# A change to a kernel

A Trainium2 kernel in raw Bass. Each change is traced through the code before it is run; then its result is given, and at the end why.

## The inputs

From the reference program:

~~~python
D_MODEL = 1024
BATCH = 1
SEQ = 512
DEPTH = 2
N_BRANCHES = 4
BRANCH_WIDTH = D_MODEL // 2
D_FF = 2816
ROPE_THETA = 10000.0
NORM_EPS = 1e-6
M2_HEAD_DIM = 64
M2_HEADS = BRANCH_WIDTH // M2_HEAD_DIM
M2_GROUPS = 2
M2_STATE = 64
M2_CONV = 4
M2_CHUNK = 128
M2_CONV_DIM = BRANCH_WIDTH + 2 * M2_GROUPS * M2_STATE
M2_IN = BRANCH_WIDTH + M2_CONV_DIM + M2_HEADS
S5_GROUP = 16
S5_GROUPS = BRANCH_WIDTH // S5_GROUP
S5_STATE = 64
S5_IN = BRANCH_WIDTH
DSA_HEAD_DIM = 64
DSA_HEADS = BRANCH_WIDTH // DSA_HEAD_DIM
DSA_IDX_HEADS = 4
DSA_IDX_DIM = 64
DSA_TOPK = 256
DSA_QBLOCK = 128
DSA_IN = 3 * BRANCH_WIDTH + DSA_IDX_HEADS * DSA_IDX_DIM + DSA_IDX_DIM + DSA_IDX_HEADS
HG_HEADS = 4
HG_KDIM = 128
HG_VDIM = BRANCH_WIDTH // HG_HEADS
HG_CHUNK = 32
HG_IN = 2 * HG_HEADS * HG_KDIM + 2 * BRANCH_WIDTH
D_IN = M2_IN + S5_IN + DSA_IN + HG_IN
IN_SPLITS = [M2_IN, M2_IN + S5_IN, M2_IN + S5_IN + DSA_IN]
kernel_name = "hybrid_gated_ssd_s5_dsa_hgrn2_macaron"
~~~

The reference program's inputs, by name, type and shape:

~~~text
x: float32 [1, 512, 1024]
positions: int32 [1, 512]
ffn1_norm: float32 [2, 1024]
ffn1_w1: float32 [2, 1024, 2816]
ffn1_w3: float32 [2, 1024, 2816]
ffn1_w2: float32 [2, 2816, 1024]
mix_norm: float32 [2, 1024]
w_in: float32 [2, 1024, 5708]
w_gate: float32 [2, 1024, 4096]
w_branch: float32 [2, 4, 512, 1024]
w_out: float32 [2, 1024, 1024]
m2_conv_w: float32 [2, 4, 768]
m2_conv_b: float32 [2, 768]
m2_dt_bias: float32 [2, 8]
m2_a_log: float32 [2, 8]
m2_d: float32 [2, 8]
m2_norm: float32 [2, 512]
s5_lam_re: float32 [2, 32, 64]
s5_lam_im: float32 [2, 32, 64]
s5_b_re: float32 [2, 32, 64, 16]
s5_b_im: float32 [2, 32, 64, 16]
s5_c_re: float32 [2, 32, 16, 64]
s5_c_im: float32 [2, 32, 16, 64]
s5_d: float32 [2, 512]
s5_log_dt: float32 [2, 32]
s5_w_glu: float32 [2, 512, 1024]
dsa_q_norm: float32 [2, 64]
dsa_k_norm: float32 [2, 64]
hg_gamma: float32 [2, 512]
hg_norm: float32 [2, 512]
ffn2_norm: float32 [2, 1024]
ffn2_w1: float32 [2, 1024, 2816]
ffn2_w3: float32 [2, 1024, 2816]
ffn2_w2: float32 [2, 2816, 1024]
~~~

## The kernel

This version passes the check below. Parts that the changes do not touch are left out, as marked.

~~~python
import math
import numpy as np
import concourse.bass as bass
from concourse import mybir
from contextlib import ExitStack
DEPTH, SEQ, DM, DFF = 2, 512, 1024, 2816
BW = DM // 2
P = 128
KT = DM // P
NB = SEQ // P
BT = BW // P
EPS = 1e-6
# ... lines 13 to 27 left out
TURN = {g: i for i, g in enumerate(ORDER)}
# ... lines 29 to 31 left out
LOTS_BY_PAIR = (1, 1, 1, 1) + (1, 1, 1, 1) + (2, 1, 1, 1) + (1, 1, 2, 1)
CONVS_BY_PAIR = {10: (0,), 11: (1,), 12: (2, 3), 13: (4,), 14: (5,)}
PICKS_BY_PAIR = (2, 2, 2, 2, 2, 2, 2, 2, 1, 1, 0, 0, 0, 0, 0, 0)
def script():
    def lots(*kinds):
        return [("lot", k, i) for k, n in kinds for i in range(n)]
    def take(fill, n):
        out = []
        while fill and (n > 0 or fill[0][0] == "merge"):
            n -= fill[0][0] != "merge"
            out.append(fill.pop(0))
        return out
    def weave(steps, fill):
        out, total, used = [], sum(step[0] != "merge" for step in fill), 0
        for i, step in enumerate(steps):
            upto = (i + 1) * total // len(steps)
            out += [step] + take(fill, upto - used)
            used = upto
        return out
    def merges(g, a=0, b=KT // 2):
        return [step for pair in range(a, b)
                for step in (("gate", g, 2 * pair), ("gate", g, 2 * pair + 1), ("branch", g, pair), ("merge", g, pair))]
    def topk(b, first, to):
# ... lines 55 to 63 stand in the diff
    fill = merges(1) + lots(("xbc", 6), ("z", 4))
    s += take(fill, 2) + [("att_start",), ("m2_dt",)] + topk(1, 4, 6) + take(fill, 2)
    picks = topk(1, 6, 8) + topk(2, 0, 8) + topk(3, 0, 8)
    late = []
    for u in range(PAIRS):
        some, picks = picks[:PICKS_BY_PAIR[u]], picks[PICKS_BY_PAIR[u]:]
        s += [("att", u)] + late + some + [("m2_conv", i) for i in CONVS_BY_PAIR.get(u, ())]
        step = take(fill, LOTS_BY_PAIR[u])
        late = [x for x in step if x[0] == "merge"]
        s += [x for x in step if x[0] != "merge"]
# ... lines 74 to 80 left out
    s += [("lot", "hf", 2), ("m2_square",), ("lot", "hf", 3), ("hg_init",), ("hg_gates", 0, 0), ("lot", "hq", 0), ("m2_norm",), ("lot", "hq", 1)]
    s += [("hg_gates", 0, 1), ("m2_end",), ("lot", "hq", 2), ("lot", "hq", 3), ("hg_start",), ("hg_gates", 0, 2)]
    fill = [("lot", "hg", 0), ("pair", "hv", 2)] + [("lot", "hg", i) for i in (1, 2, 3)] + merges(0)
# ... lines 84 to 94 left out
def mix_lots():
    lots = []
    for step in SCRIPT:
        if step[0] == "lot":
            lots.append(step[1:])
        elif step[0] == "pair":
            lots += [(step[1], step[2]), (step[1], step[2] + 1)]
        elif step[0] == "quad":
            lots += [(step[1], i) for i in range(4)]
        elif step[0] in ("glu", "out"):
            lots.append(step)
        elif step[0] in ("gate", "branch"):
            lots.append((step[0] + str(step[1]), step[2]))
# ... lines 108 to 112 left out
def outputs_of(kind):
    return 2 if kind == "glu" or kind.startswith("branch") else 1
# ... lines 115 to 119 left out
for _i, (_kind, _j) in enumerate(MIX):
# ... lines 121 to 132 left out
CON_SIZES = dict(ident=128, upper=512, blk=128, hgmask=128, hgreset=512, tvec=64, cnz=64, eye16=16,
# ... lines 134 to 141 left out
TILE = SEQ * 4
X_AT, H_AT, RING_AT = 0, 8, 24
MERGED_AT, YHL_AT, ARENA_AT = 48, 56, 64
CON_OFF = 97 * TILE + 96
def trunk(nc, x_in, positions, w_lots, par_in, s5_in, con_in, gamma_in, out, s5_taps, s5_ud, s5_wd):
    f32, f32r, i32, u32 = mybir.dt.float32, mybir.dt.float32r, mybir.dt.int32, mybir.dt.uint32
    ALU, ACT, AX = mybir.AluOpType, mybir.ActivationFunctionType, mybir.AxisListType
    MUL, ADD, SUB = ALU.mult, ALU.add, ALU.subtract
    AFT = ACT
    ctx = ExitStack()
    with ctx:
        def at(name, shape, dt, tile, byte=0):
            return nc.alloc_sbuf_tensor_at(name, shape, dt, offset=BASE + tile * TILE + byte)
# ... lines 155 to 172 left out
        roundc = at("roundc", [P, 1], f32, 0, tail + 704 + 2 * TILE)
# ... lines 174 to 177 left out
        rope_sin = at("rope_sin", [P, SEQ], f32, 0, tail + 96 + TILE)
        def C(name, a=0, b=None):
            k = CON_AT[name]
            return con[:, k + a:k + (CON_SIZES[name] if b is None else b)]
# ... lines 182 to 186 left out
        ident, ones = C("ident"), C("upper", P, 2 * P)
        small = at("small", [P, NB, 12], f32, 0, tail + 96 + 2 * TILE)
        small_t = at("small_t", [P, SEQ], f32, ARENA_AT + 31)
        m2_dt = at("m2_dt", [P, 3, NB, 8], f32, 0, tail + 288 + 2 * TILE)
        m2_ea = at("m2_ea", [P, 8], f32, 0, tail + 672 + 2 * TILE)
        A, M, Y = ARENA_AT, MERGED_AT, YHL_AT
        g_hi = at("g_hi", [P, 8, SEQ], f32r, M)
        g_lo = at("g_lo", [P, 8, SEQ], f32r, Y)
# ... lines 195 to 206 left out
        extra = -(-(tail + 704 + 2 * TILE + 32) // 32) * 32
        ones_r = at("ones_r", [P, P], f32r, 0, extra + 8 * TILE)
        s5_ca = at("s5_ca", [P, 2, 16, S5_Q + 1, 16], f32, A + 4)
        s5_pre = at("s5_pre", [P, 2, 4, 16, 32], f32, A + 13)
        s5_z = [at("s5_z%d" % i, [P, 2, 8, 32, 2], f32, t) for i, t in enumerate((M + 6, Y + 6, A + 13, A + 15))]
# ... lines 212 to 217 left out
        s5_bc = at("s5_bc", [P, 4, 16, 16], f32, 0, extra)
        s5_bp = at("s5_bp", [P, 2, 16, 32], f32, 0, extra + 2 * TILE)
        s5_bbp = at("s5_bbp", [P, 2, 16, 32], f32, 0, extra + 4 * TILE)
        s5_bb = at("s5_bb", [P, 2, 16, 16], f32, 0, extra + 6 * TILE)
        s5_tap = at("s5_tap", [P, 4, 2 * P], f32, 0, extra)
        s5_s = at("s5_s", [P, 2, S5_TILES, S5_CH + 1], f32, 0, extra)
        s5_uc = at("s5_uc", [P, 4, S5_Q, S5_CH], f32, A)
        s5_u = at("s5_u", [P, 32, S5_CH], f32, A + 27)
        s5_w = [[at("s5_w_re0", [P, 8, 64, 2], f32, M + 6), at("s5_w_re1", [P, 8, 64, 2], f32, 0, extra + 6 * TILE)],
                [at("s5_w_im%d" % e, [P, 8, 64, 2], f32, A + 17 + 2 * e) for e in range(2)]]
        s5_pr = at("s5_pr", [P, 4, 2 * SEQ], f32, M)
        s5_t = at("s5_t", [P, 32, P], f32, Y)
# ... lines 230 to 234 left out
        glu_y = [at("glu_y%d" % i, [P, SEQ], f32, A + t) for i, t in enumerate((3, 12))]
        da_mb = at("da_mb", [P, 1280], f32, A)
        da_st = at("da_st", [P, 32, 4], f32, A + 2, TILE // 2)
        da_m8 = at("da_m8", [P, 8], f32, A + 2, TILE // 2 + 512)
        da_p = at("da_p", [P, 4, SEQ], f32, A + 4)
        da_pt = at("da_pt", [P, 2, SEQ], f32, A + 8)
        da_qk = at("da_qk", [P, 8, SEQ], f32, A + 13)
        da_v = at("da_v", [P, NB, BW], f32, A + 21)
        da_qi = at("da_qi", [P, 2, SEQ], f32, A + 25)
# ... lines 244 to 252 stand in the diff
        m2_xdt = at("m2_xdt", [P, NB, BW], f32, A)
        m2_e = [at("m2_e%d" % i, [P, 1280], f32, A + (4, 4, 13, 13)[i], 5120 * (i % 2)) for i in range(4)]
        m2_dp = at("m2_dp", [P, NB, 64], f32, A + 3)
        acs_t = at("acs_t", [P, SEQ], f32r, A + 9)
        acs_r = at("acs_r", [P, SEQ], f32r, A + 23)
        acs_p = at("acs_p", [P, SEQ], f32, A + 24)
        acs_sel = at("acs_sel", [P, 8], f32r, 0, extra + 7 * TILE)
        m2_rs = at("m2_rs", [P, SEQ], f32, A + 9)
        m2_xc = [at("m2_xc%d" % i, [P, SEQ], f32, 0, extra + (4 + i) * TILE) for i in range(3)] \
            + [at("m2_xc%d" % (3 + i), [P, SEQ], f32, A + t) for i, t in enumerate((25, 26, 12))]
        m2_z = at("m2_z", [P, 4, SEQ], f32, 0, extra)
# ... lines 264 to 266 left out
        m2_t = [at("m2_t%d" % i, [P, SEQ], f32, A + t) for i, t in enumerate((31, 32, 23, 24))]
# ... lines 268 to 272 left out
        hlb = at("hlb", [P, 2, 4], f32, 0, extra + 7 * TILE + 32)
        hdec = at("hdec", [P, 2, NCH], f32, 0, extra + 7 * TILE + 64)
        hst = at("hst", [P, 2, 2, NB], f32, 0, extra + 7 * TILE + 192)
# ... lines 276 to 284 left out
        banks = nc.alloc_psum_tensor("bank", [P, 8, SEQ], f32)
        bank = [banks[:, i] for i in range(8)]
        STREAM = """raw_in0 raw_in1 raw_in2 raw_in3 hi_done lo_done out_done free0 free1 free2 free3 par_in sq_done
            sq_used sum_hi_done sum_lo_done sq_sums rstd_ready h_hi_done h_done silu_done gated_done g_hi_done g_done""".split()
        MIXED = """normed_ready h_step mg_hi_done mg_done s5_in s5_step s5_args s5_powers s5_phase s5_rot
            s5_aj s5_ca_ready s5_mag_ready s5_gen s5_tap_psum s5_tap_done s5_tap_d s5_tap_out s5_w_turned s5_w_out s5_w_in
            s5_u_out s5_u_in s5_bu s5_bu_used s5_state s5_taps_in s5_y s5_y2_act s5_y2_dve s5_back s5_y_used m2_zs
            gel_hi_done gel_done glu_y_done y_hi_done y_done small_psum small_done merge_used da_sq da_low da_ms
            da_ln da_rms da_shifted da_rope da_rot_done da_rel da_relu da_score da_logit da_max da_exp da_rec da_prob
# ... lines 294 to 299 left out
        S = {}
# ... lines 301 to 330 left out
        def split_hi(act, n0, it=0, taken=False):
# ... lines 332 to 337 left out
            act.activation(w_hi[:, s], raw[:, s], AFT.Copy).then_inc(S["hi_done"], 1)
        def split_lo(eng, n0, it=0):
# ... lines 340 to 343 left out
            eng.tensor_tensor(w_lo[:, s], raw[:, s], w_hi[:, s].bitcast(f32), SUB).then_inc(S["lo_done"], 1)
# ... lines 345 to 370 left out
        def _(pe):
# ... lines 372 to 422 left out
            def ffn(which, nb):
                n, g0 = nb, G(which)
                for th, J in enumerate(THIRDS):
# ... lines 426 to 535 left out
            def lot(kind, i):
                n = LOT_AT[(kind, i)]
                gemm_h(n, ready=("h_done", H(2 * KT)) if n == MIX0 + 4 else None)
            def out(i):
# ... lines 540 to 542 left out
                elif i > 1:
# ... lines 544 to 548 left out
            def glu(i):
                n = LOT_AT[("glu", i)]
# ... lines 551 to 553 left out
            def turn_small():
                wait_taken(pe, out_at("ks", 0))
                for b in range(NB):
                    m = pe.transpose(bank[7][:, 16 * b:16 * b + 12], small_t[64:76, P * b:P * (b + 1)],
                                     C("ident")[64:76, 64:76])
                m.then_inc(S["small_psum"], 1)
            def gate(g, i):
                gemm_h(LOT_AT[("gate%d" % g, i)])
            def branch(g, pair):
                n, ready = LOT_AT[("branch%d" % g, pair)], None
# ... lines 564 to 579 left out
            def s5_out(phase):
# ... lines 581 to 600 left out
            def s5_back():
                for f in range(2):
# ... lines 603 to 609 left out
                    m.then_inc(S["s5_back"], 1)
            def s5_end():
                pass
            def merge(g, pair):
                pass
            def glu_mul(i):
# ... lines 616 to 622 stand in the diff
            def da_rope(g, a, b):
                pass
            def da_norm(g):
                if g == 0:
                    pe.wait_ge(S["da_relu"], 12)
# ... lines 628 to 636 stand in the diff
                    wait_taken(pe, out_at("ks", 0))
                    wait_taken(pe, out_at("qi", 1))
                else:
                    pe.wait_ge(S["da_relu"], 4 * (b - 1))
                for hh in range(4):
                    r = slice(64 * (hh % 2), 64 * (hh % 2) + 64)
# ... lines 643 to 656 left out
            def turn(u, e):
# ... lines 658 to 664 left out
                elif v:
# ... lines 666 to 706 left out
            def m2_acs(phase):
# ... lines 708 to 712 left out
                else:
                    pe.wait_ge(S["m2_acs_sum"], 1)
                    pe.wait_ge(S["m2_acs_hi"], 2)
                    for b in range(NB):
                        m = pe.transpose(bank[5][:, 8 * b:8 * b + 8], acs_p[0:8, P * b:P * (b + 1)],
                                         C("ident")[0:8, 0:8])
                    m.then_inc(S["m2_acs_turn"], 1)
            def m2_prep(phase):
# ... lines 721 to 733 left out
                for j in ((0,), (1,), (2, 3))[phase - 3]:
                    at_ = P * 2 if j == 3 else 0
                    for g in range(2):
# ... lines 737 to 739 left out
                        elif j < 3:
# ... lines 741 to 743 left out
            def decays(h):
# ... lines 745 to 747 left out
                elif h == 1:
# ... lines 749 to 756 left out
            def m2_pair(p):
# ... lines 758 to 760 left out
                elif p >= 2:
# ... lines 762 to 824 left out
                m.then_inc(S["hg_op"], 1)
            def hg_norm(h):
                pe.wait_ge(S["hg_o"], NB * (h + 1))
                for j in range(NB):
                    m = pe.transpose(bank[7][:, P * j:P * (j + 1)], he[:, h % 2, 1, P * j:P * (j + 1)], ident)
                m.then_inc(S["hg_turn"], 1)
# ... lines 831 to 837 stand in the diff
                         m2_dt=m2_dt_, m2_silu=m2_silu, m2_acs=m2_acs, m2_lead=m2_lead, m2_pair=m2_pair,
                         m2_norm=m2_norm, m2_end=m2_end, hg_start=hg_start, hg_gates=hg_gates, hg_head=hg_head,
                         hg_norm=hg_norm, hg_end=hg_end, hg_scale=hg_scale, hg_init=hg_init,
                         m2_square=m2_square)
            def mixing():
                for step in SCRIPT:
                    STEPS[step[0]](*step[1:])
# ... lines 845 to 853 left out
        def _(sp):
            upper, freq = CON_AT["blk"], CON_AT["invfreq"]
# ... lines 856 to 877 left out
            for layer in range(DEPTH):
# ... lines 879 to 963 left out
                sp.wait_ge(S["da_rope"], 4)
# ... lines 965 to 987 left out
        def _(pool):
# ... lines 989 to 998 left out
            def s5_matrices():
# ... lines 1000 to 1002 left out
                pool.tensor_tensor(s5_mag[:, :, :], s5_k[:, 12].unsqueeze(2).broadcast_to(wide),
                                   C("cnz").unsqueeze(1).broadcast_to(wide), MUL).then_inc(S["s5_mag_ready"], 1)
                for out, b, w in ((s5_bbp, s5_bp, 32), (s5_bb, s5_bc, 16)):
                    qre, qim = (s5_k[:, i].unsqueeze(2).broadcast_to([P, 16, w]) for i in (19, 20))
                    s5_products(out[:, 0], b[:, 0], qre, b[:, 1], qim, SUB)
                    s5_products(out[:, 1], b[:, 1], qre, b[:, 0], qim, ADD)
                for t in range(4):
# ... lines 1010 to 1014 left out
                    s5_products(s5_ca[:, 1, r], cre, an, cim, ar, SUB)
                pool.sem_inc(S["s5_ca_ready"], 1)
                for b in range(4):
# ... lines 1018 to 1023 left out
                    s5_products(pre[1], bim, ar, bre, an, SUB)
                pool.memset(s5_tap[:, :, 0:P], 0.0).then_inc(S["s5_gen"], 1)
            def mixing():
                pool.wait_ge(S["lo_done"], LOT(MIX0 + 4))
                for step in SCRIPT:
                    if step[0] == "lot":
                        after(*step[1:])
                    elif step[0] == "pair":
                        after(step[1], step[2])
                        after(step[1], step[2] + 1)
                    elif step[0] == "quad":
                        pool.wait_ge(S["lo_done"], LOT(LOT_AT[step[1:]] + 5))
                        for i in range(1, 4):
                            after(step[1], i)
# ... lines 1038 to 1047 stand in the diff
            for layer in range(DEPTH):
                OUT.layer = layer
                s5_matrices()
                mixing()
                if layer < DEPTH - 1:
                    pool.wait_ge(S["g_done"], G(1) + 1)
# ... lines 1054 to 1056 left out
        def _(act):
# ... lines 1058 to 1060 left out
            def tile_of(r, i, t):
# ... lines 1062 to 1064 left out
                act.activation(h_hi[:, i], x[:, i], AFT.Copy, scale=PC(GAIN[r], i)).then_inc(S["h_hi_done"], 1)
# ... lines 1066 to 1072 left out
            def rstd_of(r):
                if R(r):
                    act.wait_ge(S["sq_used"], KT * (R(r) + 1))
                    act.activation(sum_hi[:, :], sq_sum[:, :], AFT.Copy).then_inc(S["sum_hi_done"], 1)
# ... lines 1077 to 1080 left out
            def ffn(which, nb):
# ... lines 1082 to 1088 left out
                for th, J in enumerate(THIRDS):
                    def up(it, ahead=False):
                        for q in range(2):
# ... lines 1092 to 1100 left out
                            act.activation(g_hi[:, it * 2 + q], gated[:, q], AFT.Copy).then_inc(S["g_hi_done"], 1)
# ... lines 1102 to 1126 left out
            def trig():
                act.wait_ge(S["p_ang"], 2)
                act.activation(rope_sin[:, :], ang[:, 0], AFT.Sin, scale=C("sign", 0, 1)).then_inc(S["p_trig"], 1)
# ... lines 1130 to 1133 left out
            def s5_prepare(phase):
# ... lines 1135 to 1138 left out
                elif phase == 1:
# ... lines 1140 to 1145 left out
                elif phase == 2:
# ... lines 1147 to 1151 left out
                elif phase == 4:
                    act.wait_ge(S["s5_tap_psum"], 1)
                    act.wait_ge(S["s5_gen"], 1)
                    act.activation(s5_tap[:, :, P:2 * P], bank[4][:, :].rearrange("p (a b) -> p a b", b=P), AFT.Copy) \
                       .then_inc(S["s5_tap_done"], 1)
            def evac(dst, n, func=AFT.Copy, **kw):
# ... lines 1158 to 1162 left out
            def split_y(g, i, src, scale=1.0):
                if TURN[g]:
                    wait_out(act, out_at("branch%d" % ORDER[TURN[g] - 1], KT // 2 - 1, 1))
                act.activation(y_hi[:, i], src, AFT.Copy, scale=scale).then_inc(S["y_hi_done"], 1)
            def pair(kind, i):
                n, dst = LOT_AT[(kind, i)], da_v if kind == "v" else hv
                for half in range(2):
# ... lines 1170 to 1172 left out
                    act.activation(dst[:, 2 * half:2 * half + 2, P * i:P * (i + 2)], src, AFT.Copy) \
# ... lines 1174 to 1176 left out
            def lot(kind, i):
                n = LOT_AT[(kind, i)]
                if kind == "ks":
# ... lines 1180 to 1182 left out
                    act.activation(small_t[64:76, :], src[64:76, :], AFT.Copy)
                    act.activation(da_ki[0:64, :], src[0:64, :], AFT.Copy)
                    act.activation(da_ki[64:128, :], src[0:64, :], AFT.Copy).then_inc(S["free%d" % (t % 4)], 1)
                    split_hi(act, n + 4)
                elif kind in ("q", "k"):
# ... lines 1188 to 1190 left out
                elif kind == "qi":
                    evac(da_qi[:, i], n)
                elif kind == "xbc":
# ... lines 1194 to 1196 left out
                elif kind == "z":
                    evac(m2_z[:, i], n)
                elif kind == "hf":
# ... lines 1200 to 1202 left out
                elif kind == "hq":
# ... lines 1204 to 1206 left out
                elif kind == "hg":
# ... lines 1208 to 1211 left out
            def out_start(phase):
                for i in (range(KT - 2), range(KT - 2, KT))[phase]:
                    act.wait_ge(S["merge_used"], KT * (len(ORDER) - 1) + i + 1)
                    act.activation(mg_hi[:, i], merged[:, i], AFT.Copy).then_inc(S["mg_hi_done"], 1)
            def turn_small():
                act.wait_ge(S["small_psum"], 1)
                src = bank[7][:, 0:64].rearrange("p (b m) -> p b m", m=16)[:, :, 0:12]
                act.activation(small[:, :, :], src, AFT.Copy).then_inc(S["small_done"], 1)
            def gate(g, i):
                n = LOT_AT[("gate%d" % g, i)]
# ... lines 1222 to 1229 left out
            def branch(g, pair):
                split_hi(act, LOT_AT[("branch%d" % g, pair)] + 4)
            def merge(g, pair):
                pass
            def quad(kind, i):
                n = LOT_AT[(kind, i)]
                rstd_of(1)
                for k in range(KT):
# ... lines 1238 to 1244 left out
                    act.activation(h_hi[:, k], normed[:, k % 2], AFT.Copy).then_inc(S["h_hi_done"], 1)
# ... lines 1246 to 1249 left out
            def s5_out(phase):
                if phase:
                    for f in range(2):
                        act.wait_ge(S["s5_y"], f + 1)
                        act.activation(y_columns(f, 0), y_bank(f, 0), AFT.Copy).then_inc(S["s5_y2_act"], 1)
            def s5_back():
                pass
            def s5_end():
                for i in range(4):
                    f, a = i % 2, i // 2
                    act.wait_ge(S["s5_back"], f + 1)
# ... lines 1261 to 1266 left out
                    act.activation(gel_hi[:, i], gel[:, i % 2], AFT.Copy).then_inc(S["gel_hi_done"], 1)
            def glu(i):
                n = LOT_AT[("glu", i)]
                t = OUT[n] + 1
                wait_out(act, t)
                if i >= 2:
                    act.wait_ge(S["glu_y_done"], i - 1)
                act.activation(glu_th[:, i % 2], bank[t % 4][:, :], AFT.Tanh, scale=0.5).then_inc(S["free%d" % (t % 4)], 1)
                split_hi(act, n + 4)
            def glu_mul(i):
                pass
# ... lines 1278 to 1289 stand in the diff
                wait_taken(act, out_at("qk"[g], 3))
                for j in range(4):
                    act.activation(da_t[g][:, j], da_qk[:, 4 * g + j], AFT.Square).then_inc(S["da_sq"], 1)
            def da_rope(g, a, b):
                pass
            def da_norm(g):
                for j in range(4):
                    act.wait_ge(S["da_ms"], 4 * g + j + 1)
                    act.activation(da_t[g][:, j], bank[4 + j][:, :], AFT.Ln, scale=1.0 / 64, bias=epsc[:, :]) \
                       .then_inc(S["da_ln"], 1)
                for j in range(4):
                    act.wait_ge(S["da_ln"], 4 * g + j + 1)
                    act.activation(da_t[g][:, j], da_t[g][:, j], AFT.Exp, scale=-0.5).then_inc(S["da_rms"], 1)
            def da_index(b):
# ... lines 1304 to 1318 left out
            def scale(u):
                hp, b = UNITS[u]
                w = P * (b + 1)
                for v in (2 * u, 2 * u + 1):
                    act.wait_ge(S["da_rec"], v + 1)
                    act.activation(da_p[:, v % 4, 0:w], da_p[:, v % 4, 0:w], AFT.Copy, scale=da_st[:, v, 3:4]) \
                       .then_inc(S["da_prob"], 1)
            def copy(u, e):
# ... lines 1327 to 1331 left out
                act.activation(da_pt[:, e, 0:w], turn_bank(u, e)[:, 0:w], AFT.Copy).then_inc(S["da_pt_ready"], 1)
            def high_att(b, src=bank[7][:, :].rearrange("p (h t) -> p h t", t=P)):
                wait_out(act, out_at("branch%d" % ORDER[TURN[2] - 1], KT // 2 - 1, 1))
                act.activation(y_hi[:, :, P * b:P * (b + 1)], src, AFT.Copy).then_inc(S["y_hi_done"], 1)
# ... lines 1336 to 1339 left out
            def att(u):
# ... lines 1341 to 1345 left out
                if hp == 0 and b:
                    act.wait_ge(S["da_pv"], u)
                    if b == 1:
                        act.wait_ge(S["da_rot_done"], 8)
                        act.activation(da_o[:, :, :].rearrange("p h t -> p (h t)"), bank[7][:, :], AFT.Copy) \
                           .then_inc(S["da_o_done"], 1)
                    elif b == 2:
# ... lines 1353 to 1377 left out
            def m2_acs(phase):
                if phase == 0:
                    act.wait_ge(S["m2_acs_sum"], 1)
                    act.activation(acs_t[32:64, :], acs_p[32:64, :], AFT.Copy).then_inc(S["m2_acs_hi"], 1)
                    act.activation(acs_r[0:32, :], acs_p[0:32, :], AFT.Copy).then_inc(S["m2_acs_hi"], 1)
# ... lines 1383 to 1394 left out
            def m2_square():
# ... lines 1396 to 1399 left out
                act.activation(m2_sh[:, :], m2_t[0][:, :], AFT.Copy).then_inc(S["m2_sq"], 1)
# ... lines 1401 to 1416 left out
            def hg_gates(h, phase):
# ... lines 1418 to 1424 left out
                elif phase == 1:
# ... lines 1426 to 1434 left out
            def hg_head(h, phase):
                if phase == 0:
                    act.wait_ge(S["hg_ket"], h + 1)
                    act.activation(hken[:, :, :].rearrange("p a b -> p (a b)"), bank[5][:, :], AFT.Copy) \
                       .then_inc(S["hg_ken"], 1)
                elif phase == 2:
# ... lines 1441 to 1444 left out
                    act.wait_ge(S["hg_sq"], NB * (h + 1))
                    chain(act.activation(hst[:, h % 2, 1], hst[:, h % 2, 0], AFT.Ln, bias=epsc[:, :]))
                    act.activation(hst[:, h % 2, 1], hst[:, h % 2, 1], AFT.Exp, scale=-0.5).then_inc(S["hg_rms"], 1)
            def hg_norm(h):
                pass
            def hg_end(h):
# ... lines 1451 to 1457 stand in the diff
                         m2_dt=m2_dt_, m2_silu=m2_silu, m2_acs=m2_acs, m2_lead=m2_lead, m2_pair=m2_pair,
                         m2_norm=m2_norm, m2_end=m2_end, hg_start=hg_start, hg_gates=hg_gates, hg_head=hg_head,
                         hg_norm=hg_norm, hg_end=hg_end, hg_scale=hg_scale, hg_init=hg_init,
                         m2_square=m2_square)
            def mixing():
                for step, then in zip(SCRIPT, SCRIPT[1:] + [(None,)]):
# ... lines 1464 to 1466 left out
                    STEPS[step[0]](*step[1:])
            for layer in range(DEPTH):
# ... lines 1469 to 1471 left out
                else:
                    act.wait_ge(S["p_seq"], 2)
                    act.activation(warm, epsc, AFT.Copy)
                    act.wait_ge(S["par_in"], 16)
                    for k in range(KT):
                        act.wait_ge(S["c_x%d" % k], 16 if k == 0 or k % 2 else 32)
                        act.activation(h_hi[:, k], x[:, k], AFT.Copy, scale=PC(GAIN[0], k)).then_inc(S["h_hi_done"], 1)
                        if k == 0:
                            act.wait_ge(S["c_w0"], 16)
                        elif k % 2:
                            act.wait_ge(S["raw_in%d" % (k // 2)], 16)
                        act.activation(w_hi_k[:, k], raw_k[:, k], AFT.Copy).then_inc(S["hi_done" if k % 2 else "p_hi"], 1)
# ... lines 1484 to 1491 left out
        def _(dve):
# ... lines 1493 to 1506 left out
            def low_sum(r):
                V.wait_ge(S["sum_hi_done"], R(r))
                V.tensor_tensor(sum_lo[:, :], sq_sum[:, :], sum_hi[:, :].bitcast(f32), SUB).then_inc(S["sum_lo_done"], 1)
            def low(r, i):
                V.wait_ge(S["h_hi_done"], H(H_RAW[r] + i + 1))
                V.scalar_tensor_tensor(h_lo[:, i], x[:, i], PC(GAIN[r], i), h_hi[:, i].bitcast(f32), MUL, SUB) \
# ... lines 1513 to 1516 left out
            def normalise_h():
                low_sum(1)
                V.wait_ge(S["rstd_ready"], R(2))
                def rest(i):
                    V.wait_ge(S["h_hi_done"], H(2 * KT + i + 1))
                    V.tensor_tensor(h_lo[:, i], normed[:, i % 2], h_hi[:, i].bitcast(f32), SUB) \
# ... lines 1523 to 1543 left out
            def ffn(which, nb):
# ... lines 1545 to 1551 left out
                for th, J in enumerate(THIRDS):
                    def up(it, ahead=False):
                        for q in range(2):
# ... lines 1555 to 1567 left out
                            V.tensor_tensor(g_lo[:, it * 2 + q], gated[:, q], g_hi[:, it * 2 + q].bitcast(f32), SUB) \
# ... lines 1569 to 1607 left out
            def low_y(g, i, src, scale=None):
                V.wait_ge(S["y_hi_done"], BT * TURN[g] + i + 1)
                hi = y_hi[:, i].bitcast(f32)
                ins = TT(y_lo[:, i], src, hi, SUB) if scale is None else STT(y_lo[:, i], src, scale, hi, MUL, SUB)
                ins.then_inc(S["y_done"], 1)
            def lot(kind, i):
# ... lines 1614 to 1621 left out
            def out_start(phase):
                for i in (range(KT - 2), range(KT - 2, KT))[phase]:
                    V.wait_ge(S["merge_used"], KT * (len(ORDER) - 1) + i + 1)
                    V.wait_ge(S["mg_hi_done"], i + 1)
                    TT(mg_lo[:, i], merged[:, i], mg_hi[:, i].bitcast(f32), SUB).then_inc(S["mg_done"], 1)
            def turn_small():
                pass
            def gate(g, i):
                pass
            def branch(g, pair):
                pass
            def merge(g, pair):
                for e in range(2):
                    i = 2 * pair + e
                    tp, tg = out_at("branch%d" % g, pair, e), out_at("gate%d" % g, i)
# ... lines 1637 to 1647 left out
            def s5_prepare(phase):
                pw = lambda i: s5_pw[:, i]
                ends = lambda i: K(i).unsqueeze(2).broadcast_to([P, 16, S5_POW])
                powers = C("powers", 0, S5_POW).unsqueeze(1).broadcast_to([P, 16, S5_POW])
                if phase == 0:
# ... lines 1653 to 1657 left out
                    chain(TT(K(5), K(2), K(4), SUB))
# ... lines 1659 to 1662 left out
                    TT(pw(1), pw(1), pw(2), SUB).then_inc(S["s5_args"], 1)
                elif phase == 1:
                    wide = [P, S5_TILES, S5_CH]
                    turns = C("tvec").unsqueeze(1).broadcast_to(wide)
# ... lines 1667 to 1669 left out
                    chain(TT(K(8), K(6), K(7), SUB))
                    chain(TS(K(9), K(8), ROUND13, -ROUND13, ADD, ADD))
                    chain(TT(K(10), K(8), K(9), SUB))
# ... lines 1673 to 1676 left out
                    chain(TT(s5_sin[:, :, :], s5_sin[:, :, :], s5_cos[:, :, :], SUB))
# ... lines 1678 to 1694 left out
                    chain(TT(K(17), K(17), K(18), SUB))
                    chain(TT(K(19), K(15), K(14), MUL))
                    TT(K(20), K(17), K(14), MUL).then_inc(S["s5_aj"], 1)
                elif phase == 3:
# ... lines 1699 to 1706 left out
                elif phase == 4:
                    V.wait_ge(S["s5_tap_done"], 1)
                    for j in range(4):
                        tap = s5_tap[:, j, P:P + 16]
                        STT(tap, C("eye16"), PC("s5_d", j), tap, MUL, ADD).then_inc(S["s5_tap_d"], 1)
            def quad(kind, i):
                normalise_h()
            def s5_in_():
# ... lines 1715 to 1730 left out
                chain(TT(pr[2], pr[2], pr[3], SUB))
# ... lines 1732 to 1736 left out
                do(TT(s5_s[:, 0, :, 1:S5_CH + 1], rows(pr[1]), rows(pr[3]), SUB))
                do(TT(pr[0], pr[0], sn, MUL))
                chain(TT(pr[2], pr[2], cs, MUL))
                do(V.tensor_copy(blk_r[:, :], C("blk")))
                TT(s5_s[:, 1, :, 1:S5_CH + 1], rows(pr[0]), rows(pr[2]), ADD).then_inc(S["s5_state"], 1)
            def s5_out(phase):
# ... lines 1743 to 1746 left out
            def s5_back():
                pass
            def s5_end():
                for i in range(4):
                    V.wait_ge(S["gel_hi_done"], i + 1)
                    TT(gel_lo[:, i], gel[:, i % 2], gel_hi[:, i].bitcast(f32), SUB).then_inc(S["gel_done"], 1)
            def glu(i):
                pass
            def glu_mul(i):
                t = OUT[LOT_AT[("glu", i)]]
                wait_out(V, t)
                wait_taken(V, t + 1)
                if i >= 2:
                    V.wait_ge(S["y_done"], i - 1)
                STT(glu_y[i % 2][:, :], glu_th[:, i % 2], 1.0, bank[t % 4][:, :], ADD, MUL).then_inc(S["free%d" % (t % 4)], 1)
                wait_taken(V, t)
# ... lines 1763 to 1769 stand in the diff
            def da_rope(g, a, b):
                gain = ("q_norm", "k_norm")[g]
                V.wait_ge(S["da_shifted"], 16 * 4 * (g + 1))
                for j in range(a, b):
                    V.wait_ge(S["da_sq"], 8 * g + j + 1)
                    qk = da_qk[:, 4 * g + j]
                    do(STT(da_s[:, j], da_s[:, j], PR(gain + "_s"), rope_sin[:, :], MUL, MUL))
                    chain(STT(qk, qk, PR(gain), rope_cos[:, :], MUL, MUL))
                    TT(qk, qk, da_s[:, j], ADD).then_inc(S["da_rope"], 1)
            def da_norm(g):
                for j in range(4):
                    V.wait_ge(S["da_rms"], 4 * g + j + 1)
                    V.wait_ge(S["da_rope"], 4 * g + j + 1)
                    TT(da_qk[:, 4 * g + j], da_qk[:, 4 * g + j], da_t[g][:, j], MUL).then_inc(S["da_rot_done"], 1)
            def da_index(b):
                if b == 1:
                    V.wait_ge(S["small_done"], 1)
                    chain(V.tensor_copy(da_mb[:, 0:P], C("cmask")))
                w = P * (b + 1)
                scores = da_mb[:, DA_OFF[b]:DA_OFF[b] + w]
                for hh in range(4):
# ... lines 1791 to 1794 left out
                    elif hh < 3:
# ... lines 1796 to 1799 left out
                chain(TT(scores[:, P * b:w], scores[:, P * b:w], C("cmask"), ADD))
# ... lines 1801 to 1823 left out
            def low_att(b, src=bank[7][:, :].rearrange("p (h t) -> p h t", t=P)):
                V.wait_ge(S["y_hi_done"], BT * TURN[2] + b + 1)
                t = slice(P * b, P * (b + 1))
                TT(y_lo[:, :, t], src, y_hi[:, :, t].bitcast(f32), SUB) \
# ... lines 1828 to 1850 left out
            def m2_dt_():
# ... lines 1852 to 1856 left out
                TT(acs_sel[0:64, :], C("ident")[0:64, 0:8], C("ident")[0:64, 32:40], ADD).then_inc(S["m2_sel"], 1)
# ... lines 1858 to 1868 left out
            def m2_acs(phase):
                if phase == 0:
# ... lines 1871 to 1874 left out
                    TT(acs_r[32:64, :], acs_p[32:64, :], acs_t[32:64, :].bitcast(f32), SUB).then_inc(S["m2_acs_lo"], 1)
# ... lines 1876 to 1879 left out
            def m2_prep(phase):
# ... lines 1881 to 1885 left out
                for j in ((0,), (1,), (2, 3))[phase - 3] if phase > 2 else ():
                    for g in range(2):
                        V.wait_ge(S["m2_cbp"], 8 if j > 1 else 2 * j + g + 1)
                        w, at_ = SEQ - P * j, P * 2 if j == 3 else 0
                        TT(m2_cb[:, g, M2_OFF[j]:M2_OFF[j] + w], bank[6 + g][:, at_:at_ + w], C("upper", 0, w), MUL) \
# ... lines 1891 to 1893 left out
            def segments(h):
# ... lines 1895 to 1897 left out
                for j in range(NB):
                    ins = TS(m2_e[h % 4][:, M2_OFF[j]:M2_OFF[j] + SEQ - P * j], bank[4 + h % 2][:, P * j:SEQ],
                             D(2)[:, j, h:h + 1], 0.0, SUB, ALU.min)
# ... lines 1901 to 1923 left out
            def m2_square():
# ... lines 1925 to 1934 left out
                TT(m2_sl[:, :], m2_t[0][:, :], m2_sh[:, :].bitcast(f32), SUB).then_inc(S["m2_sum"], 1)
# ... lines 1936 to 1949 left out
            def hg_gates(h, phase):
# ... lines 1951 to 1961 left out
                elif phase == 1:
                    V.wait_ge(S["hg_lf"], h + 1)
                    V.tensor_tensor_scan(X[1], C("hgreset"), X[0], 0.0, MUL, ADD).then_inc(S["hg_cum"], 1)
                    V.wait_ge(S["hg_cum"], h + 1)
                    cum = chunks(X[1])
                    TT(chunks(X[3]), cum[:, :, HG_CHUNK - 1:HG_CHUNK].broadcast_to([P, NCH, HG_CHUNK]), cum, SUB) \
# ... lines 1968 to 1975 left out
            def hg_head(h, phase):
                if phase == 0:
                    V.wait_ge(S["hg_attp"], h + 1)
                    V.copy_predicated(hatt[:, :, :], C("hgmask").bitcast(u32).unsqueeze(1).broadcast_to([P, NB, P]),
                                      bank[4][:, :].rearrange("p (b q) -> p b q", q=P)).then_inc(S["hg_att"], 1)
                elif phase == 1:
# ... lines 1982 to 1999 left out
            def hg_norm(h):
                wait_taken(V, out_at("hg", h))
                chain(TS(hg[:, h], hg[:, h], 1.0, PC("hg_norm", h), ADD, MUL))
                V.wait_ge(S["hg_turn"], h + 1)
                TT(hf[:, h], bank[7][:, :], hg[:, h], MUL).then_inc(S["hg_yn"], 1)
            def hg_end(h):
# ... lines 2006 to 2012 stand in the diff
                         m2_dt=m2_dt_, m2_silu=m2_silu, m2_acs=m2_acs, m2_lead=m2_lead, m2_pair=m2_pair,
                         m2_norm=m2_norm, m2_end=m2_end, hg_start=hg_start, hg_gates=hg_gates, hg_head=hg_head,
                         hg_norm=hg_norm, hg_end=hg_end, hg_scale=hg_scale, hg_init=hg_init,
                         m2_square=m2_square)
            def mixing(layer):
                layer_at[0] = layer
                for step in SCRIPT:
                    STEPS[step[0]](*step[1:])
# ... lines 2021 to 2024 left out
            def angles():
# ... lines 2026 to 2031 left out
                pdo(V.tensor_scalar(ang[:, 0], ang[:, 2], C("invfreq", 0, 1), None, MUL))
# ... lines 2033 to 2046 left out
                for l in range(DEPTH):
                    ins = V.tensor_tensor(gtmp[:, 0, l], gam[:, l], gtmp[:, 2, 0], SUB)
# ... lines 2049 to 2060 left out
            for layer in range(DEPTH):
# ... lines 2062 to 2064 left out
                else:
                    def first_low(k):
                        low(0, k)
                        first_hi(V, k)
                        V.tensor_tensor(w_lo_k[:, k], raw_k[:, k], w_hi_k[:, k].bitcast(f32), SUB) \
# ... lines 2070 to 2083 left out
def kernel(**inputs):
# ... lines 2085 to 2089 left out
    def lots(w):
        L, K, M = w.shape
# ... lines 2092 to 2109 left out
    parts = dict(z=lots(w_in[:, :, 0:BW]), xbc=lots(w_in[:, :, BW:2 * BW + 256]), u=lots(w_in[:, :, s5:s5 + BW]),
                 q=lots(w_in[:, :, da:da + BW]), k=lots(w_in[:, :, da + BW:da + 2 * BW]),
                 v=lots(w_in[:, :, da + 2 * BW:da + 3 * BW]), qi=lots(w_in[:, :, da + 3 * BW:da + 3 * BW + 256]))
    ki = w_in[:, :, da + 3 * BW + 256:da + 3 * BW + 320]
    parts["ks"] = lots(_np.concatenate([ki, w_in[:, :, hg - 4:hg], w_in[:, :, s5 - 8:s5]], 2))
    for i, name in enumerate(("hq", "hf", "hv", "hg")):
        parts[name] = lots(w_in[:, :, hg + BW * i:hg + BW * (i + 1)])
    for g in range(4):
        parts["gate%d" % g] = lots(a["w_gate"][:, :, DM * g:DM * (g + 1)])
        w = lots(a["w_branch"][:, g])
        parts["branch%d" % g] = _np.concatenate([w[:, 0::2], w[:, 1::2]], 3)
    w = lots(a["s5_w_glu"])
    parts["glu"] = _np.concatenate([w[:, 0:4], w[:, 4:8]], 3)
# ... lines 2123 to 2143 left out
    for i, (name, perm) in enumerate((("s5_b_re", None), ("s5_b_im", None), ("s5_c_re", 1), ("s5_c_im", 1))):
# ... lines 2145 to 2157 left out
    put("blk", r[:, None] // 64 == r[None, :] // 64)
# ... lines 2159 to 2182 left out
~~~

## The check

Each version is built for the chip and then run in the instruction-level simulator with its race detector on. The run must end, and the outputs must be finite and agree with the reference within bounds. A version can fail by a data race, a semaphore race, a deadlock, NaN or inf, wrong values, a read of memory that it has not written, or a refusal by the build. The simulator fills memory that was never written with NaN and refuses most reads of bytes that still belong to an earlier tile. The race detector takes semaphore waits and drains, with what follows from them, as order. Queue order serves between TensorE's matmuls and transposes, except in the row-tile case below; on another engine it does not order a compute instruction's write after an earlier compute instruction's read, whatever the distance. It also counts as data races, when nothing orders them, two engines on one PSUM bank and 32-partition quadrant, reads included; two matmuls from different row tiles of one tiling mode into one bank and quadrant; and two Pool instructions in which different Q7 cores both read or both write the same 16 partitions, the cores being counted from each operand's start partition. A wait on an engine's compute instruction covers its earlier compute instructions. Most reads of SBUF or PSUM bytes last written under another tensor's name are refused, padding included.

## Change 1, to the kernel above

~~~diff
--- before.py
+++ after.py
@@ -55,9 +55,9 @@
         return [("da_topk", b, phase) for phase in range(first, to)]
     s = [("quad", "u", 0)] + lots(("ks", 1)) + [("lot", "q", 0), ("turn_small",)]
     s += [("lot", "q", 1), ("lot", "q", 2), ("s5_in",), ("lot", "q", 3), ("lot", "k", 0), ("s5_out", 0)]
-    s += [("lot", "k", 1), ("lot", "k", 2), ("s5_out", 1), ("da_square", 0), ("da_rope", 0, 0, 2), ("da_high", 0), ("lot", "qi", 0), ("s5_back",)]
+    s += [("lot", "k", 1), ("lot", "k", 2), ("s5_out", 1), ("da_square", 0), ("da_high",), ("da_rope", 0, 0, 2), ("lot", "qi", 0), ("s5_back",)]
     s += [("s5_end",), ("lot", "qi", 1), ("da_rope", 0, 2, 4), ("lot", "k", 3), ("da_index", 1), ("da_square", 1), ("glu", 0)]
-    s += [("da_index", 2), ("glu_mul", 0), ("da_rope", 1, 0, 4), ("glu", 1), ("da_high", 1), ("da_index", 3)]
+    s += [("da_index", 2), ("glu_mul", 0), ("da_rope", 1, 0, 4), ("glu", 1), ("da_index", 3)]
     s += [("glu_end", 0), ("glu_mul", 1)]
     s += [("pair", "v", 0), ("glu_end", 1)] + topk(1, 0, 2) + [("da_norm", 0), ("glu", 2), ("glu_mul", 2), ("da_norm", 1)]
     s += [("glu", 3), ("glu_end", 2), ("glu_mul", 3)] + topk(1, 2, 4) + [("pair", "v", 2), ("m2_decay",), ("glu_end", 3)]
@@ -244,9 +244,8 @@
         da_ki = at("da_ki", [P, SEQ], f32, 0, extra + 5 * TILE)
         da_s = at("da_s", [P, 4, SEQ], f32, A + 4)
         da_t = [at("da_tq", [P, 4, SEQ], f32, 0, extra), at("da_tk", [P, 4, SEQ], f32, A + 8)]
-        da_lo = [at("da_lo_q", [P, 4, SEQ], f32r, 0, extra), at("da_lo_k", [P, 4, SEQ], f32r, A + 8)]
-        da_hi = [[at("da_hi%d" % j, [P, SEQ], f32r, t) for j, t in enumerate((Y + 2, Y + 3, Y + 6, Y + 7))],
-                 [at("da_hi%d" % (4 + j), [P, SEQ], f32r, A + 4 + j) for j in range(4)]]
+        da_lo = at("da_lo", [P, 4, SEQ], f32r, 0, extra)
+        da_hi = [at("da_hi%d" % j, [P, SEQ], f32r, t) for j, t in enumerate((Y + 2, Y + 3, Y + 6, Y + 7))]
         blk_r = at("blk_r", [P, P], f32r, 0, extra + 7 * TILE + 1024)
         da_r = at("da_r", [P, 4, SEQ], f32, A + 27)
         da_o = at("da_o", [P, 4, P], f32, 0, extra + 6 * TILE)
@@ -616,7 +615,7 @@
                 pass
             def glu_end(i):
                 pass
-            def da_high_(g):
+            def da_high():
                 pass
             def da_square(g):
                 pass
@@ -628,9 +627,13 @@
                 else:
                     pe.wait_ge(S["da_ln"], 4)
                 for j in range(4):
-                    pe.wait_ge(S["da_low"], 4 * g + j + 1)
-                    pe.matmul(bank[4 + j][:, :], blk_r[:, :], da_hi[g][j][:, :], start=True, stop=False)
-                    pe.matmul(bank[4 + j][:, :], blk_r[:, :], da_lo[g][:, j], start=False, stop=True).then_inc(S["da_ms"], 1)
+                    if g == 0:
+                        pe.wait_ge(S["da_low"], j + 1)
+                        pe.matmul(bank[4 + j][:, :], blk_r[:, :], da_hi[j][:, :], start=True, stop=False)
+                        pe.matmul(bank[4 + j][:, :], blk_r[:, :], da_lo[:, j], start=False, stop=True).then_inc(S["da_ms"], 1)
+                    else:
+                        pe.wait_ge(S["da_sq"], 8 + j + 1)
+                        pe.matmul(bank[4 + j][:, :], C("blk"), da_t[1][:, j], start=True, stop=True).then_inc(S["da_ms"], 1)
             def da_index(b):
                 if b == 1:
                     pe.wait_ge(S["s5_y_used"], 4)
@@ -831,7 +834,7 @@
             def hg_end(h):
                 pass
             STEPS = dict(lot=lot, pair=pair, turn_small=turn_small, out=out, out_start=out_start, glu=glu, glu_mul=glu_mul, glu_end=glu_end,
-                         gate=gate, branch=branch, merge=merge, da_square=da_square, da_high=da_high_,
+                         gate=gate, branch=branch, merge=merge, da_square=da_square, da_high=da_high,
                          quad=quad, s5_in=s5_in_, s5_out=s5_out, s5_back=s5_back,
                          s5_end=s5_end, da_norm=da_norm, da_rope=da_rope, da_index=da_index, da_topk=da_topk, att_start=att_start,
                          att=att, att_end=att_end, m2_decay=m2_decay, m2_conv=m2_conv, m2_prep=m2_prep,
@@ -1038,10 +1041,9 @@
                     elif step[0] in ("glu", "out"):
                         after(*step)
                     elif step[0] == "da_high":
-                        g = step[1]
                         for j in range(4):
-                            pool.wait_ge(S["da_sq"], 8 * g + 4 + j + 1)
-                            pool.tensor_tensor(da_lo[g][:, j], da_t[g][:, j], da_hi[g][j][:, :].bitcast(f32), SUB) \
+                            pool.wait_ge(S["da_sq"], 4 + j + 1)
+                            pool.tensor_tensor(da_lo[:, j], da_t[0][:, j], da_hi[j][:, :].bitcast(f32), SUB) \
                                 .then_inc(S["da_low"], 1)
                     elif step[0] in ("gate", "branch"):
                         after(step[0] + str(step[1]), step[2])
@@ -1278,12 +1280,10 @@
             def glu_end(i):
                 act.wait_ge(S["glu_y_done"], i + 1)
                 split_y(1, i, glu_y[i % 2][:, :], scale=0.5)
-            def da_high_(g):
-                if g:
-                    act.wait_ge(S["da_rope"], 8)
+            def da_high():
                 for j in range(4):
-                    act.wait_ge(S["da_sq"], 8 * g + j + 1)
-                    act.activation(da_hi[g][j][:, :], da_t[g][:, j], AFT.Copy).then_inc(S["da_sq"], 1)
+                    act.wait_ge(S["da_sq"], j + 1)
+                    act.activation(da_hi[j][:, :], da_t[0][:, j], AFT.Copy).then_inc(S["da_sq"], 1)
             def da_square(g):
                 if g:
                     act.wait_ge(S["gel_done"], 4)
@@ -1451,7 +1451,7 @@
                 act.wait_ge(S["hg_yn"], h + 1)
                 split_y(3, h, hf[:, h], scale=0.5)
             STEPS = dict(lot=lot, pair=pair, turn_small=turn_small, out=out, out_start=out_start, glu=glu, glu_mul=glu_mul, glu_end=glu_end,
-                         gate=gate, branch=branch, merge=merge, da_square=da_square, da_high=da_high_,
+                         gate=gate, branch=branch, merge=merge, da_square=da_square, da_high=da_high,
                          quad=quad, s5_in=s5_in_, s5_out=s5_out, s5_back=s5_back,
                          s5_end=s5_end, da_norm=da_norm, da_rope=da_rope, da_index=da_index, da_topk=da_topk, att_start=att_start,
                          att=att, att_end=att_end, m2_decay=m2_decay, m2_conv=m2_conv, m2_prep=m2_prep,
@@ -1763,7 +1763,7 @@
                 V.sem_inc(S["glu_y_done"], 1)
             def glu_end(i):
                 low_y(1, i, glu_y[i % 2][:, :], 0.5)
-            def da_high_(g):
+            def da_high():
                 pass
             def da_square(g):
                 pass
@@ -2006,7 +2006,7 @@
                 low_y(3, h, hf[:, h], 0.5)
             layer_at = [None]
             STEPS = dict(lot=lot, pair=pair, turn_small=turn_small, out=out, out_start=out_start, glu=glu, glu_mul=glu_mul, glu_end=glu_end,
-                         gate=gate, branch=branch, merge=merge, da_square=da_square, da_high=da_high_,
+                         gate=gate, branch=branch, merge=merge, da_square=da_square, da_high=da_high,
                          quad=quad, s5_in=s5_in_, s5_out=s5_out, s5_back=s5_back,
                          s5_end=s5_end, da_norm=da_norm, da_rope=da_rope, da_index=da_index, da_topk=da_topk, att_start=att_start,
                          att=att, att_end=att_end, m2_decay=m2_decay, m2_conv=m2_conv, m2_prep=m2_prep,
~~~

### Trace

1. Hunks in order.
- Script: `("da_high", 0)` becomes `("da_high",)` and moves ahead of `("da_rope", 0, 0, 2)`; `("da_high", 1)` between `("glu", 1)` and `("da_index", 3)` is dropped.
- Buffers: `da_lo_k` (A+8) and the four key-side `da_hi4..7` (A+4..A+7) go; `da_lo` at `extra` and `da_hi` at Y+2, Y+3, Y+6, Y+7 stay.
- PE `da_norm`: g=0 keeps two f32r matmuls; g=1 waits for `da_sq` and runs one matmul of `C("blk")` by `da_t[1][:, j]` into banks 4..7.
- Pool `da_high`: only g=0, with `da_sq` waits 5..8.
- ACT `da_high`: only g=0; the wait for `da_rope` 8 goes with g=1.
- The DVE stub and the three `STEPS` tables are renamed.

2. Calls. Is any engine left with the wrong arity? `STEPS[step[0]](*step[1:])` with `("da_high",)` calls `da_high()`, and PE, ACT and DVE each define it with no argument and list `da_high=da_high`. Pool compares `step[0]` and no longer reads `step[1]`. The printed branches of `mix_lots` do not index this step. Remaining `da_lo[:, j]` and `da_hi[j]` uses match the flattened shapes.

3. Does the move alter work on an engine? `da_rope` is `pass` on PE and ACT, Pool has no branch for it, and `da_high` is `pass` on DVE. Each engine therefore issues the same g=0 instructions in the same order. ACT's loop also looks at `then`; lines 1464 to 1466, which use it, are left out.

4. `da_sq` counts in one layer. ACT square(0) makes 1..4, da_high makes 5..8, square(1) makes 9..12; formerly another four made 13..16.
- ACT da_high waits j+1: 1..4, the squares.
- Pool waits `4 + j + 1`: 5, 6, 7, 8, the copies.
- DVE rope waits `8 * g + j + 1`: 1..4 for q, 9..12 for k, as before.
- PE g=1 waits `8 + j + 1`: 9, 10, 11, 12, exactly square j of the keys.
All increments come from ACT instructions, which run FIFO, so no different engine can meet one of these waits. The layer bookkeeping is in left-out lines; the printed waits carry no layer term, and nothing printed fixes a total of 16.

5. `da_low` now reaches 4 instead of 8. Printed waits: PE `j + 1` for g=0, at most 4. The g=1 wait for 5..8 has gone with its producer, so no printed wait is left without an increment. `da_ms` still gets four per g: g=1 gives 5..8, which ACT's `4 * g + j + 1` awaits. `da_ln` and `da_rms` are unchanged.

6. The new matmul's legality. `C("blk")` is a [128,128] slice of the constant tensor, handled as f32 elsewhere (`V.tensor_copy(blk_r[:, :], C("blk"))`, `C("hgmask").bitcast(u32)`). `da_t[1][:, j]` is f32 [128,512]. Both operands are SBUF f32; the output is 512 fp32 columns, 2048 bytes, one bank, which matches the Trainium skill's PSUM limit of one bank per matmul output. `start=True, stop=True` makes it a group of its own, so it clears the bits of the g=0 group and overwrites.

7. Values. `blk` holds 1 where row and column fall in the same 64-group and is symmetric, so the stationary transpose is harmless. The product is the sum of squares over 64 channels, the same quantity that hi plus lo gave. ACT still applies `scale=1.0 / 64` in the Ln. Full f32 does not need the split.

8. Is `C("blk")` loaded before PE reads it? DVE copies it into `blk_r` in `s5_in` before the `s5_state` increment, and PE at g=1 waits for `da_ln` 4, which follows the g=0 matmuls that multiply by `blk_r`. Those matmuls need ordering after the DVE copy; the PE line that provides it is left out, but the passing g=0 read of `blk_r` is unchanged, and behind it DVE's read already depends on the constant's DMA.

9. `da_t[1]` at A+8..A+11: who writes and reads it now? ACT Square writes `da_tk`, PE reads `da_tk` after `da_sq` 9..12, ACT Ln overwrites it after `da_ms` 5..8, ACT Exp follows `da_ln`, DVE reads after `da_rms`. Could a neighbour write there in between? `da_s` ends at A+7, `glu_y` sits at A+3 and A+12, `da_qk` begins at A+13; `da_pt` (A+8, A+9) and `acs_t` (A+9) belong to attention and m2, after `da_norm(1)`. The old alias `da_lo_k` would have changed the name over these bytes, and it is gone. The read finds its own tensor.

10. Banks 4..7 for g=1. PE waits for `da_ln` 4, so ACT has read all four banks of g=0 before bank 4 is rewritten. ACT reads bank 4+j only after `da_ms` 5+j. No engine overlap is opened.

11. The removed ACT wait for `da_rope` 8. It protected `da_s` (A+4..A+7) against `da_hi4..7`, which ACT wrote there. Does a later ACT write lean on it? `da_p` shares A+4..A+7, first written in attention. Its scores come from rotated `da_qk`, produced by DVE `da_norm(1)` after all of DVE's `da_rope(1)`; a wait on DVE's `da_rot_done` covers the earlier rope. The PE wait before the first score lies in left-out lines, but the data dependence runs through `da_rot_done`, so the route does not pass through the deleted wait.

12. Between the deleted step and attention ACT does, among other steps, `da_index(3)` (`da_r`, A+27), glu steps, `pair` v (A+21..A+24) and the Lns. `glu` waits for `glu_y_done` from i=2, `split_y` for the previous branch where needed, and Ln for `da_ms`. The waits that guard `da_r` are left out; the same function at b=2 already ran before the deleted step, so its reuse of `da_r` did not start with that wait.

13. PE formerly gained knowledge of Pool and of DVE rope through `da_low` 5..8. After it PE needs weights, which come through the lot waits, and `da_qk`, which comes through rotation. Pool loses waits for 13..16; its next writes are split residues gated inside `after`, whose lines are left out, with producers of their own.

14. Deadlock. At `da_norm(1)` PE needs square(1), which precedes it in the script and waits for `gel_done` 4 and the last k lot, both earlier. ACT no longer stalls on the DMA-fed key rope at `da_high`, so a dependency vanishes rather than a cycle forming.

15. Weighing. No fault follows from the printed lines. The riskiest new access is PE's read of `da_t[1][:, j]`, closed before it by `pe.wait_ge(S["da_sq"], 8 + j + 1)` and after it by ACT's wait for `da_ms`. What remains uncertain is hidden reliance on the removed `da_rope` and `da_low` waits, or on the old totals. The forecast is that the version passes.

Verdict before the run: it passes the check (chance of passing: 87 in 100).

### Result

The version passed the check. It also gave the right result on a Trainium2 chip.

## Why change 1 passed

A near version failed with a data race:

~~~text
RaceCondition: Single-core race (core 0)
WRITE(da_v_127) without proper synchronization with prior op READ(da_hi6_141) which is Pool instruction #90, but this WRITE is only synchronized with Pool instructions through #85.
Prior Instruction I-12740 :  PL TensorTensor wait:S[da_sq]>=15 out=[dt.float32r@da_lo_k_134_set+1024:[[2048, 128], [1, 512]]] in=[dt.float32@da_tk_132_set+1024:[[2048, 128], [1, 512]], dt.float32@da_hi6_141_set:[[512, 128], [1, 512]]] op=AluOpType.subtract  update:S[da_low]++1
[cut]
~~~

From that version to this one (the hunks that bear on the fault; 6 others are left out):

~~~diff
--- before.py
+++ after.py
@@ -56,7 +56,7 @@
     s = [("quad", "u", 0)] + lots(("ks", 1)) + [("lot", "q", 0), ("turn_small",)]
     s += [("lot", "q", 1), ("lot", "q", 2), ("s5_in",), ("lot", "q", 3), ("lot", "k", 0), ("s5_out", 0)]
-    s += [("lot", "k", 1), ("lot", "k", 2), ("s5_out", 1), ("da_square", 0), ("da_high", 0), ("da_low", 0), ("da_rope", 0, 0, 2), ("lot", "qi", 0), ("s5_back",)]
-    s += [("s5_end",), ("lot", "qi", 1), ("da_rope", 0, 2, 4), ("lot", "k", 3), ("da_index", 1), ("da_square", 1), ("da_high", 1), ("glu", 0)]
-    s += [("da_index", 2), ("glu_mul", 0), ("da_rope", 1, 0, 4), ("glu", 1), ("da_low", 1), ("da_index", 3)]
+    s += [("lot", "k", 1), ("lot", "k", 2), ("s5_out", 1), ("da_square", 0), ("da_high",), ("da_rope", 0, 0, 2), ("lot", "qi", 0), ("s5_back",)]
+    s += [("s5_end",), ("lot", "qi", 1), ("da_rope", 0, 2, 4), ("lot", "k", 3), ("da_index", 1), ("da_square", 1), ("glu", 0)]
+    s += [("da_index", 2), ("glu_mul", 0), ("da_rope", 1, 0, 4), ("glu", 1), ("da_index", 3)]
     s += [("glu_end", 0), ("glu_mul", 1)]
     s += [("pair", "v", 0), ("glu_end", 1)] + topk(1, 0, 2) + [("da_norm", 0), ("glu", 2), ("glu_mul", 2), ("da_norm", 1)]
@@ -245,7 +245,6 @@
         da_s = at("da_s", [P, 4, SEQ], f32, A + 4)
         da_t = [at("da_tq", [P, 4, SEQ], f32, 0, extra), at("da_tk", [P, 4, SEQ], f32, A + 8)]
-        da_lo = [at("da_lo_q", [P, 4, SEQ], f32r, 0, extra), at("da_lo_k", [P, 4, SEQ], f32r, A + 8)]
-        da_hi = [[at("da_hi%d" % j, [P, SEQ], f32r, t) for j, t in enumerate((Y + 2, Y + 3, Y + 6, Y + 7))],
-                 [at("da_hi%d" % (4 + j), [P, SEQ], f32r, t, b) for j, (t, b) in enumerate(((0, extra + 4 * TILE), (0, extra + 6 * TILE), (A + 23, 0), (A + 24, 0)))]]
+        da_lo = at("da_lo", [P, 4, SEQ], f32r, 0, extra)
+        da_hi = [at("da_hi%d" % j, [P, SEQ], f32r, t) for j, t in enumerate((Y + 2, Y + 3, Y + 6, Y + 7))]
         blk_r = at("blk_r", [P, P], f32r, 0, extra + 7 * TILE + 1024)
         da_r = at("da_r", [P, 4, SEQ], f32, A + 27)
@@ -631,7 +628,11 @@
                     pe.wait_ge(S["da_ln"], 4)
                 for j in range(4):
-                    pe.wait_ge(S["da_low"], 4 * g + j + 1)
-                    pe.matmul(bank[4 + j][:, :], blk_r[:, :], da_hi[g][j][:, :], start=True, stop=False)
-                    pe.matmul(bank[4 + j][:, :], blk_r[:, :], da_lo[g][:, j], start=False, stop=True).then_inc(S["da_ms"], 1)
+                    if g == 0:
+                        pe.wait_ge(S["da_low"], j + 1)
+                        pe.matmul(bank[4 + j][:, :], blk_r[:, :], da_hi[j][:, :], start=True, stop=False)
+                        pe.matmul(bank[4 + j][:, :], blk_r[:, :], da_lo[:, j], start=False, stop=True).then_inc(S["da_ms"], 1)
+                    else:
+                        pe.wait_ge(S["da_sq"], 8 + j + 1)
+                        pe.matmul(bank[4 + j][:, :], C("blk"), da_t[1][:, j], start=True, stop=True).then_inc(S["da_ms"], 1)
             def da_index(b):
                 if b == 1:
@@ -1040,9 +1041,8 @@
                     elif step[0] in ("glu", "out"):
                         after(*step)
-                    elif step[0] == "da_low":
-                        g = step[1]
+                    elif step[0] == "da_high":
                         for j in range(4):
-                            pool.wait_ge(S["da_sq"], 8 * g + 4 + j + 1)
-                            pool.tensor_tensor(da_lo[g][:, j], da_t[g][:, j], da_hi[g][j][:, :].bitcast(f32), SUB) \
+                            pool.wait_ge(S["da_sq"], 4 + j + 1)
+                            pool.tensor_tensor(da_lo[:, j], da_t[0][:, j], da_hi[j][:, :].bitcast(f32), SUB) \
                                 .then_inc(S["da_low"], 1)
                     elif step[0] in ("gate", "branch"):
~~~

The likeliest place to break is the key-side square `da_tk` (A+8 to A+11): PE now reads it directly. `pe.wait_ge(S["da_sq"], 8 + j + 1)`, values 9 to 12, puts ACT's four squares before the matmuls. ACT's `act.wait_ge(S["da_ms"], 4 * g + j + 1)`, values 5 to 8, puts each matmul before the Ln that overwrites the slice. Both rules are in the code.

The near version kept a Pool subtraction for the keys, with `da_hi6` at A+23 and `da_hi7` at A+24. Those tiles are `da_v[:, 2]` and `da_v[:, 3]`. Its `("da_low", 1)` stands before `("pair", "v", 0)`, but the consumer of `da_low` 5 to 8 is PE's `da_norm(1)`, after it. The write of `da_v`, likely ACT's copy in `pair`, was ordered with Pool only through #85; the read of `da_hi6`, waiting for `da_sq` 15, was #90. The message decides that: different queues, no wait.

Here the key-side `da_hi` buffers and the Pool subtraction are both gone, so nothing of this step reads A+23 before `da_v` is written. In the kernel before the change `da_hi6` sat at A+6, outside `da_v`.

The trace in hindsight. The forecast was right. Step 9 decided it: writer, reader and overwriter of `da_tk` each carry a wait, and step 4's recount holds (1 to 4 squares, 5 to 8 copies, 9 to 12 key squares). Step 12 named `pair` v at A+21 to A+24, the very tiles of the near fault. Steps 3, 4, 8, 11, 12 and 13 rested partly on left-out lines: the use of `then`, the layer bookkeeping, PE's wait on `blk_r`, the first score's wait, `da_r`'s guards, and `after`. The pass settles, for the simulator, the doubt about reliance on the removed `da_rope` and `da_low` waits; the chip run gave the right result separately.

To carry over. When a split through scratch buffers is replaced by a direct matmul, check that the source buffer's next overwrite waits on the matmul, and that no other buffer's reuse depended on the removed waits. Scratch placed in a later tensor's tiles needs all its readers, here Pool and PE, ordered before that tensor's writer.
